# A change to a kernel

A Trainium2 kernel in raw Bass. Each change is traced through the code before it is run; then its result is given, and at the end why.

## The inputs

From the reference program:

~~~python
D_MODEL = 1024
BATCH = 1
SEQ = 256
DEPTH = 1
M_HEADS = 4
M_HEAD_DIM = 128
M_WIDTH = M_HEADS * M_HEAD_DIM
M_CHUNK = 128
CONV_WIDTH = 4
N_HEADS = 8
N_KV_GROUPS = 2
N_REP = N_HEADS // N_KV_GROUPS
N_HEAD_DIM = 64
N_WIDTH = N_HEADS * N_HEAD_DIM
N_KV_WIDTH = N_KV_GROUPS * N_HEAD_DIM
CMP_BLOCK = 32
CMP_STRIDE = 16
CMP_HIDDEN = 2 * N_HEAD_DIM
SEL_BLOCK = 64
SEL_TOPK = 16
WINDOW = 512
NSA_Q_BLOCK = 64
REL_BUCKETS = 32
REL_MAX_DIST = 1024
N_BRANCH = 2
BRANCH_WIDTH = 512
D_FF = -(-8 * D_MODEL // (3 * 256)) * 256
RMS_EPS = 1e-6
BIG = 1e9
IN_SIZES = (M_WIDTH, M_WIDTH, M_WIDTH, M_WIDTH, M_HEADS, M_HEADS,
            N_WIDTH, 6 * N_KV_WIDTH, 3 * N_HEADS, N_BRANCH * D_MODEL)
D_IN_TOTAL = sum(IN_SIZES)
MEM_LEN = 256
EPS = 1e-6
GLA_HEADS = 4
GLA_DK = D_MODEL // 8
GLA_DV = D_MODEL // 4
GLA_GATE_RANK = 16
GLA_GATE_TEMP = 16.0
GLA_CHUNK = 64
DSA_HEADS = 8
DSA_KV_HEADS = 2
DSA_HEAD_DIM = 128
IDX_HEADS = 8
IDX_DIM = 64
IDX_TOPK_MAX = 256
Q_BLOCK = 128
def setup_inputs(seed=0):
    out = dict(first_inputs(seed))
    for name, value in second_inputs(seed + 1).items():
        if name != "x":
            out[name + "_2"] = value
    return out
def setup_inputs(seed=0):
    import zlib
    import numpy as np
    out = dict(_drawn_inputs(seed))
    spreads = {}
    factors = {'g_mlstm_head': 5.229,
     'g_mem_2': 8.0,
     'b_gla_a2_2': 3.368,
     'gla_norm_2': 45.553,
     'dsa_q_norm_2': 38.992,
     'dsa_k_norm_2': 35.07,
     'idx_k_norm_2': 19.335,
     'mem_q_norm_2': 8.0,
     'mem_k_norm_2': 8.0,
     'b_r1_2': 64.0,
     'b_r2_2': 48.096,
     'g_ffn_2': 8.0}
    for name, (base, spread) in spreads.items():
        noise = np.random.default_rng([zlib.crc32(name.encode()), seed]).standard_normal(out[name].shape)
        drawn = base * np.exp(spread * noise) if base else spread * noise
        out[name] = jnp.asarray(drawn.astype(out[name].dtype))
    for name, factor in factors.items():
        out[name] = (out[name] * factor).astype(out[name].dtype)
    return out
~~~

## The kernel

This version passes the check below. Parts that the changes do not touch are left out, as marked.

~~~python
from contextlib import ExitStack
import math
import numpy as np
import concourse.bass as bass
from concourse import mybir
F32 = mybir.dt.float32
F32R = mybir.dt.float32r
ALU = mybir.AluOpType
ACT = mybir.ActivationFunctionType
AX = mybir.AxisListType
P = 128
T = 256
# ... lines 13 to 20 left out
CONV = 4
MH, MD = 4, 128
NH, NG, ND = 8, 2, 64
NREP = NH // NG
CMP_BLOCK, CMP_STRIDE = 32, 16
NCMP = (T - CMP_BLOCK) // CMP_STRIDE + 1
CMP_PAIRS = CMP_BLOCK // 2
# ... lines 28 to 70 left out
def constants():
# ... lines 72 to 75 left out
    after = (i[None, :] > i[:, None]).astype(f)
    t = np.arange(T)
    ends = np.arange(NCMP) * CMP_STRIDE + CMP_BLOCK - 1
    seen = (ends[None, :] <= t[:, None]).astype(f)
    return {
# ... lines 81 to 86 left out
        "c_seen": seen.reshape(TT, P, NCMP).transpose(1, 0, 2).copy(),
# ... lines 88 to 95 left out
    def did(self, *step):
        self.n += 1
        self.plan[step] = self.n
        return self.sem, 1
    def done(self, *step):
        return self.sem, self.plan.get(step, 1)
def program(nc, dram, out, plan):
# ... lines 103 to 114 left out
    ident = sb("ident", [P, P])
# ... lines 116 to 123 left out
    cols = sb("cols", [P, 2, P])
# ... lines 125 to 136 left out
    bank = [ctx.enter_context(nc.psum_tensor(f"bank{b}", [P, 512], F32)) for b in range(8)]
    def place(offset, name, shape, dtype=F32):
        with ExitStack() as into:
            if offset:
                sb("before_" + name, [P, offset // 4], into=into)
            return sb(name, shape, dtype, into=into)
# ... lines 143 to 155 left out
    def col(name, i=0):
        tile, at = ROW[name]
        return cols[:, tile, at + i:at + i + 1]
    KB = 1024
    strip = place(0, "strip", [P, NH, T])
    mixT_hi = place(0, "mixT_hi", [P, KT, T], F32R)
    w_cmp1 = place(8 * KB, "w_cmp1_sb", [P, 2, CMP_PAIRS, P])
    blk = place(24 * KB, "blk", [P, 2, CMP_PAIRS, NG, NCMP])
    cmp_in = place(24 * KB + 3840, "cmp_in", [P, 2, NG, T + 1])
    lg2 = place(8 * KB, "lg2", [P, NREP, T])
    k_tok = place(16 * KB, "k_tok", [P, MH, MD])
    wv = place(18 * KB, "wv", [P, MH, MD + 1])
    c1 = place(18 * KB + 2080, "c1", [P, MH, MD + 1])
    hh = place(18 * KB + 4160, "hh", [P, TT, MH, MD + 1])
    hn = place(18 * KB + 8320, "hn", [P, TT, MH, MD])
    nqT = place(32 * KB, "nqT", [P, 4, T])
    qk_pre = place(36 * KB, "qk_pre", [P, 8, 3 + T])
    ysT_lo = place(36 * KB, "ysT_lo", [P, KT, T], F32R)
    AT = 36 * KB + 8288
    qk = place(AT, "qk", [P, 8, T])
    sig = place(AT + 8 * KB, "sig", [P, 8, T])
    mixT_lo = place(AT + 8 * KB, "mixT_lo", [P, KT, T], F32R)
    AT += 16 * KB
    v1 = place(AT, "v1", [P, TT, MH, MD + 1])
    AT += 4128
    sig_o = place(AT, "sig_o", [P, TT, M_W])
    mix2 = sig_o
    oh_rev = place(AT + 4 * KB, "oh_rev", [BUCKETS + 1, REV])
    rev = place(AT + 4 * KB + 1536, "rev", [NH, REV])
    kT = place(AT + 4 * KB, "kT", [P, 2, NG, T])
    v_sw = place(AT + 8 * KB, "v_sw", [P, TT, 2, N_KV])
    mergeT = place(AT + 10 * KB, "mergeT", [P, 16, T])
    pT = place(AT + 18 * KB, "pT", [P, TT, MH, P])
    yy = place(AT + 22 * KB, "yy", [P, TT, MH, P])
# ... lines 190 to 195 stand in the diff
    sb("below_first", [P, AT // 4], into=first_ctx)
    def one(name, shape, dtype=F32):
        return sb(name, shape, dtype, into=first_ctx)
    rel = one("rel", [BUCKETS + 1, NH])
    seen = one("seen", [P, TT, NCMP])
    w_cmp2k = one("w_cmp2k", [P, 2, ND])
    w_cmp2v = one("w_cmp2v", [P, ND])
    b_small = one("b_small", [P, NSMALL])
    b_vs = one("b_vs", [P, 2, N_KV])
    b_fg = one("b_fg", [P, MH])
    b_conv = one("b_conv", [P, 8])
    gate_in = one("gate_in", [P, TT, NSMALL])
    nsa_gate = one("nsa_gate", [P, TT, 3 * NH])
    fz = one("fz", [P, TT, MH])
    fa = one("fa", [P, TT, MH])
    fe = one("fe", [P, TT, MH])
    lf = one("lf", [P, TT, MH])
    bc = one("bc", [P, 2, TT, MH])
    cc = one("cc", [P, TT, MH])
    cm = one("cm", [P, TT, MH])
    cx = one("cx", [P, MH])
    m1 = one("m1", [P, MH])
    mm = one("mm", [P, TT, MH])
    w_st = one("w_st", [P, 3, MH])
    em = one("em", [P, TT, MH])
# ... lines 221 to 227 stand in the diff
    ec = one("ec", [P, TT, NH, NCMP])
    mc = one("mc", [P, TT, NH])
    sc = one("sc", [P, TT, NH])
    pcT = sig[0:NCMP, :, :].rearrange("p a b -> p (a b)").rearrange("p (t h q) -> p t h q", t=TT, h=NH)
    lg = xn[:, :, :].rearrange("p t (h k) -> p t h k", h=NREP)
    mx = one("mx", [P, 2, NREP])
    sm = one("sm", [P, 2, NREP])
    aT = qk[:, :, :].rearrange("p (b t h) (i q) -> p b t (h i) q", b=2, t=TT, i=2)
    def lg_nsa(u):
        return lg2[:, :, :] if u % 3 == 2 else lg[:, u % 3, :, :]
    first_ctx.close()
    gated = place(0, "gated", [P, 2, T])
    hT = place(2 * KB, "hT", [P, 2, T])
    h_hi, h_lo = (place((4 + 2 * i) * KB, "h_" + n, [P, 2, T], F32R) for i, n in enumerate(("hi", "lo")))
    NSMALL2 = GRANK + IDIM + IH
    R_ = NGRP + NEXP
    small2 = place(8 * KB, "small2", [P, KT, NSMALL2])
    small2_parts = place(8 * KB + 2816, "small2_parts", [P, KT, 2, NSMALL2], F32R)
    small3 = place(8 * KB, "small3", [P, KT, R_])
    EIGHT = [8 * KB + 8448 + 4608 + 8 * KB * i for i in range(11)]
    mem = place(EIGHT[0], "mem", [P, TT, D])
# ... lines 249 to 344 left out
    loads = {n: sem("load_" + n) for n in ("x", "ident", "const", "rows", "rows2", "broadcast", "rel", "small", "cmp", "broadcast2", "rev", "copies", "strip", "twice", "mem", "second",
# ... lines 346 to 352 left out
    setup_pe, setup_vec, setup_act, setup_pool = (count("setup_" + e) for e in ("pe", "vec", "act", "pool"))
    norm_pe, norm_vec, norm_act, norm_pool = (count("norm_" + e) for e in ("pe", "vec", "act", "pool"))
    in1_pe, in1_vec, in1_act = (count("in1_" + e) for e in ("pe", "vec", "act"))
    ml_pe, ml_vec, ml_act, ml_pool = (count("mlstm_" + e) for e in ("pe", "vec", "act", "pool"))
    ns_pe, ns_vec, ns_act, ns_pool = (count("nsa_" + e) for e in ("pe", "vec", "act", "pool"))
# ... lines 358 to 434 left out
    def high(act, end):
        for s in range(split["hi"], end):
# ... lines 437 to 443 left out
            act.activation(HIGHS[HI_SLOT[s]], RAWS[SLOT[s]], ACT.Copy).then_inc(w_hi_ready, 1)
# ... lines 445 to 451 left out
    def split_hi(act, name, j=0):
        high(act, min(SLAB[name] + j + 1 + HI, SLABS))
    def split_lo(vec, name, j=0):
# ... lines 455 to 476 left out
    def slab_tokens(pe, s, operand, ready=None, steps=None):
# ... lines 478 to 484 left out
    def slabs(pe, name, kind, operand, start=0, end=4, ready=None):
        for j in range(start, end):
            slab_in(pe, SLAB[name] + j)
            kind(pe, SLAB[name] + j, operand, ready if j == start else None).then_inc(slab_used, 1)
    def narrow_parts_hi(act, name, src, parts, *ready):
        for w in ready:
            act.wait_ge(*w)
        act.activation(parts[:, :, 0, :], src[:, :, :], ACT.Copy).then_inc(*norm_act.did("narrow", name))
# ... lines 493 to 528 left out
    def norm_scale(vec, name, src, dst=None):
# ... lines 530 to 533 left out
        for t in range(TT):
            vec.tensor_scalar((xn if dst is None else dst)[:, t, :], src[:, t, :], ss[:, 2 + t:3 + t], None, ALU.mult)\
               .then_inc(*norm_vec.did("scale", name, t))
# ... lines 537 to 547 left out
    def turned(act, name, n, dst, gain):
        for k in range(n):
            act.wait_ge(*norm_pe.done("turn", name, k | 1 if k | 1 < n else k))
            act.activation(dst[:, k, :], bank[4 + k // 2][:, (k % 2) * T:(k % 2 + 1) * T], ACT.Copy,
                           scale=gain(k)).then_inc(*norm_act.did("gain", name, k))
# ... lines 553 to 639 left out
    def attend_act(act, name, rstd, store, meanwhile):
        units = units_of(name)
        def exponents(n):
# ... lines 643 to 645 left out
            for h in range(4):
                src = bank[4 + 2 * n + h // 2][:, (h % 2) * T:(h % 2 + 1) * T] if name == "mem" else lg[:, n % 2, h, 0:K]
                act.activation(lg[:, n % 2, h, 0:K], src, ACT.Exp, bias=smx[:, n % 2, h:h + 1],
                               scale=rstd(tt, g)[:, h:h + 1], accum_out=ssm[:, n % 2, h:h + 1])\
# ... lines 650 to 670 left out
    def norm_gain(act, name, gain, hi):
        act.wait_ge(*setup_vec.done("cols", ROW[gain][0]))
# ... lines 673 to 754 left out
    def units_vec(vec, name, between=None, last=None):
# ... lines 756 to 777 left out
    def row_load(eng, name, src, lo=0, hi=P):
        tile, at = ROW[name]
        n = src.shape[0]
        eng.dma_start(rows[at:at + n, tile, lo:hi], src).then_inc(loads["rows2" if tile else "rows"], 16)
# ... lines 782 to 785 left out
    def _(sp):
        sp.dma_start(x[:, :, :], dram["x"][0].rearrange("(t p) d -> p t d", p=P)).then_inc(loads["x"], 16)
# ... lines 788 to 813 left out
        sp.dma_start(rows[at:at + 3, tile, :], vector_rows(b_in[C_KV:C_KV + 3 * N_KV])).then_inc(loads["rows"], 16)
        sp.dma_start(rows[at + 3:at + 4, tile, :], vector_rows(b_in[C_KV + 4 * N_KV:C_KV + 5 * N_KV]))\
            .then_inc(loads["rows"], 16)
# ... lines 817 to 820 left out
        for name, matrix, c, n in STREAM:
# ... lines 822 to 844 left out
            if name == "kv":
                sp.wait_ge(loads["rev"], 16)
                sp.dma_start(dram["rev_copies"], spread(dram["rev"], (0, P), (1, REV))).then_inc(loads["copies"], 16)
                sp.wait_ge(loads["copies"], 16)
                src = bass.AP(tensor=dram["rev_copies"].tensor, offset=P - 1,
                              ap=[[REV - 1, P], [P * REV, NH], [1, T]])
                sp.dma_start(strip[:, :, :], src).then_inc(loads["strip"], 16)
# ... lines 852 to 858 left out
    def _(pool):
# ... lines 860 to 862 left out
        pool.memset(v1[:, :, :, MD:MD + 1], 1.0).then_inc(*setup_pool.did("ones_v"))
# ... lines 864 to 875 left out
        def load(dst, src, name):
            pool.dma_start(dst, src).then_inc(loads[name], 16)
# ... lines 878 to 886 left out
        for j in range(2):
            load(w_cmp1[:, j, :, :], dram["w_cmp1"][0, j].rearrange("(n p) h -> p n h", p=P), "cmp")
        load(w_cmp2k[:, 0, :], dram["w_cmp2"][0, 0], "cmp")
        load(w_cmp2k[:, 1, :], dram["w_cmp2"][0, 0], "cmp")
        load(w_cmp2v[:, :], dram["w_cmp2"][0, 1], "cmp")
        load(seen[:, :, :], dram["c_seen"], "cmp")
        pool.wait_ge(*setup_vec.done("cols", 0))
        pool.wait_ge(loads["twice"], 16 * 4)
        evicted(pool, SLAB["kv"])
        for j in range(2):
            for g in range(NG):
                blocks = spread(cmp_in[:, j, g, 1:], (2, CMP_PAIRS), (CMP_STRIDE, NCMP))
                tile, at = ROW["pe"]
                pe_cols = along(cols[:, tile, at + CMP_PAIRS * j:at + CMP_PAIRS * (j + 1)], NCMP)
                pool.tensor_tensor(blk[:, j, :, g, :], blocks, pe_cols, ALU.add).then_inc(*ns_pool.did("blk", j, g))
# ... lines 902 to 911 left out
    def _(act):
        def load(dst, src, name):
            act.dma_start(dst, src).then_inc(loads[name], 16)
        load(ident[:, :], dram["c_ident"], "ident")
# ... lines 916 to 919 left out
        norm_square(act, "mix", x, (loads["x"], 16))
# ... lines 921 to 925 left out
        narrow_parts_hi(act, "small1", small1, small1_parts, (loads["small"], 32))
# ... lines 927 to 929 left out
        def qk_out(j):
            slab_out(act, "qk", j)
            for n in range(2):
# ... lines 933 to 935 left out
                act.activation(qk[:, m, :], half(SLAB["qk"] + j, n), ACT.Identity, bias=b_conv[:, m:m + 1],
                               scale=col("conv", 8 * (CONV - 1) + m)).then_inc(*half_read(SLAB["qk"] + j))
            split_hi(act, "qk", j)
        def silu(n):
            act.wait_ge(*ml_vec.done("conv", n))
            act.activation(qk[:, n, :], qk[:, n, :], ACT.Silu).then_inc(*ml_act.did("silu", n))
        act.wait_ge(*ml_vec.done("b_conv"))
        qk_out(0)
        act.wait_ge(*setup_vec.done("rev"))
        load(dram["rev"], rev[:, :], "rev")
        act.wait_ge(*ml_vec.done("fa"))
        act.activation(fe[:, :, :], fa[:, :, :], ACT.Exp, scale=-1.0).then_inc(*ml_act.did("fe"))
        act.wait_ge(*ml_act.done("fe"))
        act.activation(fe[:, :, :], fe[:, :, :], ACT.Ln, bias=1.0).then_inc(*ml_act.did("ln"))
# ... lines 950 to 952 left out
        split_hi(act, "nq", 0)
        split_hi(act, "nq", 1)
        for c in range(TT):
            act.wait_ge(*ml_vec.done("yy", c))
            act.activation(yy[:, c, :, :], yy[:, c, :, :], ACT.Exp, scale=-1.0).then_inc(*ml_act.did("yy", c))
        act.wait_ge(*ml_vec.done("w_st"))
        act.activation(w_st[:, :, :], w_st[:, :, :], ACT.Exp).then_inc(*ml_act.did("w_st"))
        act.wait_ge(*ml_vec.done("em"))
        act.activation(em[:, :, :], em[:, :, :], ACT.Exp, scale=-1.0).then_inc(*ml_act.did("em"))
        slab_out(act, "kv", 0)
        s = SLAB["kv"]
        for j in range(2):
            bias = col("b_kv", j)
            act.activation(cmp_in[0:ND, j, 0, 1:T + 1], half(s, j)[0:ND, :], ACT.Identity, bias=bias[0:ND, :])\
               .then_inc(*in1_act.did("cmp0", j))
            act.activation(cmp_in[ND:P, j, 1, 0:T], half(s, j)[ND:P, :], ACT.Identity, bias=bias[ND:P, :])\
               .then_inc(*half_read(s))
        split_hi(act, "kv", 0)
        slab_out(act, "kv", 1)
        act.wait_ge(loads["rev"], 16)
        s = SLAB["kv"] + 1
        for j in range(2):
            bias = col("b_kv", 2 + j)
            act.activation(kT[0:ND, j, 0, :], half(s, j)[0:ND, :], ACT.Identity, bias=bias[0:ND, :])\
               .then_inc(*in1_act.did("k0", j))
            act.activation(kT[ND:P, j, 1, :], half(s, j)[ND:P, :], ACT.Identity, bias=bias[ND:P, :])\
               .then_inc(*half_read(s))
        evicted(act, SLAB["kv"] + 1)
        for dst, src in ((cmp_in[ND:P, :, 0, 0:T], cmp_in[0:ND, :, 0, 1:T + 1]),
                         (cmp_in[0:ND, :, 1, 1:T + 1], cmp_in[ND:P, :, 1, 0:T]),
                         (kT[ND:P, :, 0, :], kT[0:ND, :, 0, :]), (kT[0:ND, :, 1, :], kT[ND:P, :, 1, :])):
            act.dma_start(dst, src).then_inc(loads["twice"], 16)
        split_hi(act, "kv", 1)
        for n in range(4):
            silu(n)
        split_hi(act, "kv", 2)
# ... lines 989 to 1004 stand in the diff
        for n, b in enumerate((6, 4)):
            act.wait_ge(*ml_pe.done("c1", n))
            act.activation(c1[:, 2 * n:2 * n + 2, :], pair(b), ACT.Copy).then_inc(*ml_act.did("c1", n))
        for c, banks in enumerate(((5, 7), (6, 4))):
            for n, b in enumerate(banks):
                act.wait_ge(*ml_pe.done("num", c, n))
                act.activation(hh[:, c, 2 * n:2 * n + 2, :], pair(b), ACT.Copy).then_inc(*ml_act.did("num", c, n))
        evicted(act, SLAB["vo"] + 3)
        act.activation(sig_o[:, :, :], sig_o[:, :, :], ACT.Sigmoid).then_inc(*ml_act.did("sig_o"))
        def merge_gate(j):
            slab_out(act, "merge", j)
            for n in range(2):
                act.activation(mergeT[:, 2 * j + n, :], half(SLAB["merge"] + j, n), ACT.Identity,
                               bias=col("b_merge", 2 * j + n)).then_inc(*half_read(SLAB["merge"] + j))
            if j < 3:
                split_hi(act, "merge", j)
        merge_gate(0)
        act.wait_ge(*ns_vec.done("lc"))
        act.activation(ec[:, :, :, :], lc[:, :, :, :], ACT.Exp).then_inc(*ns_act.did("ec"))
        merge_gate(1)
        for k in range(4):
            act.wait_ge(*ml_pe.done("yT", k // 2))
            act.activation(ysT_hi[:, k, :], bank[2 + k // 2][:, (k % 2) * T:(k % 2) * T + T], ACT.Copy,
                           scale=col("g_head", k)).then_inc(*ml_act.did("yT", k))
        def compressed_turned(*which):
            for n in which:
                act.wait_ge(*ns_pe.done("pcT", n))
                act.activation(pcT[:, n // 2, (n % 2) * 4:(n % 2) * 4 + 4, :],
                               bank[PC_BANK[n]][0:NCMP, :].rearrange("p (h q) -> p h q", h=4),
                               ACT.Copy).then_inc(*ns_act.did("pcT", n))
        def exponents(u):
            K = (u // 4 + 1) * P
            act.wait_ge(*ns_vec.done("mx", u))
            for n in range(NREP):
                act.activation(lg_nsa(u)[:, n, 0:K], lg_nsa(u)[:, n, 0:K], ACT.Exp, bias=mx[:, u % 2, n:n + 1],
                               accum_out=sm[:, u % 2, n:n + 1])\
                   .then_inc(*(ns_act.did("exp", u) if n == NREP - 1 else ns_act.did("exp_", u, n)))
        exponents(0)
        merge_gate(2)
        for u in range(8):
# ... lines 1045 to 1053 left out
            for kt in range(tt + 1):
                act.wait_ge(*ns_pe.done("aT", u, kt))
                if kt == 0 and u >= 2:
                    act.wait_ge(*ns_pe.done("av", u // 2 - 1))
                act.activation(aT[:, br, kt, :, :], bank[6 + kt][:, :].rearrange("p (h q) -> p h q", h=NREP),
                               ACT.Copy).then_inc(*ns_act.did("aT", u, kt))
            split_hi(act, "merge", FILL.get(u, 2))
            if u in (4, 7):
                t = u // 7
                act.wait_ge(*ns_pe.done("av", 2 * t + 1))
                act.activation(ysT_hi[:, 4:8, t * P:t * P + P],
                               bank[2 + t][:, :].rearrange("p (h q) -> p h q", h=4),
                               ACT.Copy).then_inc(*ns_act.did("yT", t))
# ... lines 1067 to 1071 left out
        for j in range(4):
            if j < 3:
                split_hi(act, "branch", j)
            act.wait_ge(*mix_vec.done("mix", j))
            act.activation(mixT_hi[:, 2 * j:2 * j + 2, :].rearrange("p n t -> p (n t)"), mix2[:, 0, :], ACT.Copy)\
               .then_inc(*mix_act.did("hi", j))
            split_hi(act, "branch", j)
        for j in range(2):
            split_hi(act, "out", j)
# ... lines 1081 to 1089 left out
        def in_ffn(e):
            if e == 2:
                norm_square(act, "mem", mem, (loads["mem"], 16))
                narrow_parts_hi(act, "small2", small2, small2_parts, (loads["narrow"], 32))
        def after_ffn():
            norm_gain(act, "mem", "g_mem", memT_hi)
            for b in (2, 3):
                slab_out(act, "ffn", 3 * (FF // SW) - 1)
                act.activation(x[:, 1, (b % 2) * 512:(b % 2 + 1) * 512], bank[b][:, :], ACT.Copy)\
# ... lines 1099 to 1102 left out
        def mem_out(start, end):
            for j in range(start, end):
                slab_out(act, "memkv", j)
                for t in range(TT):
                    act.activation((mk if j < 4 else mv)[:, t, (j % 4) * SW:(j % 4 + 1) * SW],
                                   half(SLAB["memkv"] + j, t), ACT.Copy).then_inc(*half_read(SLAB["memkv"] + j))
                split_hi(act, "memkv", j)
        def gqk_out(start, end):
            for j in range(start, end):
                slab_out(act, "gqk", j)
                for n in range(2):
                    act.activation(gqk[:, 2 * j + n, :], half(SLAB["gqk"] + j, n), ACT.Copy)\
                       .then_inc(*half_read(SLAB["gqk"] + j))
                split_hi(act, "gqk", j)
        def tokens_out(name, dst, start, end, first=0):
            for j in range(start, end):
                slab_out(act, name, j)
                for t in range(TT):
                    act.activation(dst[:, t, (j - first) * SW:(j - first + 1) * SW], half(SLAB[name] + j, t), ACT.Copy)\
                       .then_inc(*half_read(SLAB[name] + j))
                split_hi(act, name, j)
        def iq_out(j):
            slab_out(act, "iq", j)
            for n in range(2):
                act.activation(iqT[:, 2 * j + n, :], half(SLAB["iq"] + j, n), ACT.Copy)\
                   .then_inc(*half_read(SLAB["iq"] + j))
            split_hi(act, "iq", j)
# ... lines 1130 to 1186 left out
        act.activation(lz[:, :, :], lz[:, :, :], ACT.Exp, scale=-1.0).then_inc(*b2_act.did("lz"))
# ... lines 1188 to 1197 left out
        def gate_exponents():
            for t in range(TT):
                act.wait_ge(*b2_pe.done("cum", t))
                act.activation(cum[:, :, t * P:(t + 1) * P], bank[4 + t][:, :].rearrange("p (h q) -> p h q", h=GH),
                               ACT.Copy).then_inc(*b2_act.did("cum", t))
            act.wait_ge(*b2_act.done("cum", 1))
            act.activation(ex[:, :, :], cum[:, :, :], ACT.Exp, scale=1 / GTEMP).then_inc(*b2_act.did("ex", 0))
            act.activation(ki[:, :, :], cum[:, :, :], ACT.Exp, scale=-1 / GTEMP).then_inc(*b2_act.did("ex", 1))
# ... lines 1206 to 1218 left out
        act.activation(ex[:, :, :], cum[:, :, :], ACT.Exp, scale=1 / GTEMP).then_inc(*b2_act.did("ex", 2))
# ... lines 1220 to 1272 left out
        def raw_high(lo, hi):
            act.activation(x_hi[:, :, lo:hi], x[:, :, lo:hi], ACT.Copy).then_inc(*moe_act.did("x_hi", hi))
# ... lines 1275 to 1279 left out
        def raw_turned(j):
            act.wait_ge(*moe_pe.done("turn", j))
            for k in (2 * j, 2 * j + 1):
                act.activation(xT_raw[:, k, :], bank[4 + j][:, (k % 2) * T:(k % 2 + 1) * T], ACT.Copy,
                               scale=col("g_ffn2", k)).then_inc(*moe_act.did("xT", k))
# ... lines 1285 to 1322 left out
        for u in range(NU):
# ... lines 1324 to 1338 left out
            if u == 1:
                for k in range(KT):
                    act.wait_ge(*moe_pe.done("gather_over"))
                    act.activation(xgo[0][:, k, :], bank[6 + k // 4][:, (k % 4) * P:(k % 4 + 1) * P], ACT.Copy,
                                   scale=col("g_ffn2", k)).then_inc(*moe_act.did("over", k))
            if 4 <= u < 4 + NT:
                act.wait_ge(*moe_pe.done("onehotT", u - 4))
                act.activation(onehotT[:, u - 4, :], bank[3][:, 0:T], ACT.Copy).then_inc(*moe_act.did("onehotT", u - 4))
# ... lines 1347 to 1350 left out
    def _(vec):
        tt_, ts_, stt_ = vec.tensor_tensor, vec.tensor_scalar, vec.scalar_tensor_tensor
        def columns(tile):
            vec.wait_ge(*setup_pe.done("cols", tile))
            vec.tensor_copy(cols[:, tile, 0:NROWS[tile]], bank[2 + tile][:, 0:NROWS[tile]])\
               .then_inc(*setup_vec.did("cols", tile))
# ... lines 1357 to 1362 left out
        vec.wait_ge(*setup_vec.done("cols", 0))
        tile, at = ROW["conv"]
        at_b = ROW["b_qk"][1]
        tt_(b_conv[:, :], cols[:, tile, at + 8 * (CONV - 1):at + 8 * CONV], cols[:, tile, at_b:at_b + 8], ALU.mult)\
            .then_inc(*ml_vec.did("b_conv"))
        vec.wait_ge(*in1_pe.done("small"))
        vec.wait_ge(loads["broadcast"], 16 * 3)
# ... lines 1370 to 1380 left out
        vec.tensor_copy(rev[:, :], bank[3][0:NH, 0:REV]).then_inc(*setup_vec.did("rev"))
        def conv(n):
            vec.wait_ge(*in1_act.done("qk_pre", n))
            for j in range(CONV - 1):
                w = cols[:, ROW["conv"][0], ROW["conv"][1] + 8 * j + n:ROW["conv"][1] + 8 * j + n + 1]
# ... lines 1386 to 1394 left out
        vec.wait_ge(*ml_act.done("ln"))
# ... lines 1396 to 1400 left out
        vec.wait_ge(*ml_pe.done("bc"))
# ... lines 1402 to 1409 left out
        for c in range(TT):
            vec.wait_ge(*ml_pe.done("crow", c))
            vec.wait_ge(loads["const"], 16 * 3)
# ... lines 1413 to 1434 left out
        for j in range(2):
            slab_out(vec, "nq", j)
            s = SLAB["nq"] + j
            for n in range(2):
                ts_(nqT[:, 2 * j + n, :], half(s, n), col("b_nq", 2 * j + n), ND ** -0.5,
# ... lines 1440 to 1444 left out
        for c in range(TT):
            vec.wait_ge(*ml_pe.done("mrow", c))
# ... lines 1447 to 1449 left out
                ins.then_inc(*(ml_vec.did("yy", c) if h == MH - 1 else ml_vec.did("yy_", c, h)))
        conv(7)
        split_lo(vec, "kv", 0)
        split_lo(vec, "kv", 1)
        vec.wait_ge(loads["broadcast2"], 16 * 3)
        slab_out(vec, "kv", 2)
        s = SLAB["kv"] + 2
        for t in range(TT):
            tt_(v_sw[:, t, :, :], half(s, t).rearrange("p (a n) -> p a n", a=2), b_vs[:, :, :], ALU.add)\
                .then_inc(*half_read(s))
        split_lo(vec, "kv", 2)
        def vo_out(j):
            slab_out(vec, "vo", j)
            s = SLAB["vo"] + j
            for t in range(TT):
                if j < 2:
                    dst = v1[:, t, 2 * j:2 * j + 2, 0:MD]
                    src = half(s, t).rearrange("p (h d) -> p h d", h=2)
                    b = b_vo[:, j * SW:(j + 1) * SW].rearrange("p (h d) -> p h d", h=2)
                else:
                    dst, src = sig_o[:, t, (j - 2) * SW:(j - 1) * SW], half(s, t)
                    b = b_vo[:, j * SW:(j + 1) * SW]
# ... lines 1472 to 1495 stand in the diff
            for i in range(2):
                h = 2 * n + i
                stt_(hh[:, 1, h, :], bank[b][:, i * (MD + 1):(i + 1) * (MD + 1)], w_st[:, 1, h:h + 1],
                     hh[:, 1, h, :], ALU.mult, ALU.add).then_inc(*ml_vec.did("hh", h))
        vec.wait_ge(*ml_act.done("em"))
        vec.wait_ge(*ml_vec.done("hh", 3))
        for c in range(TT):
            stt_(den[:, c, :], hh[:, c, :, MD], -1.0, hh[:, c, :, MD], ALU.mult, ALU.max).then_inc(*ml_vec.did("abs", c))
            tt_(yy[:, c, :, :], hh[:, c, :, 0:MD], hh[:, c, :, 0:MD], ALU.mult).then_inc(*ml_vec.did("hsq", c))
        vec.wait_ge(*ml_vec.done("abs", 1))
        tt_(den[:, :, :], den[:, :, :], em[:, :, :], ALU.max).then_inc(*ml_vec.did("den", 1))
        for c in range(TT):
            vec.wait_ge(*ml_vec.done("hsq", c))
            vec.tensor_reduce(hss[:, c, :], yy[:, c, :, :], AX.X, ALU.add).then_inc(*ml_vec.did("ssq", c))
        vec.wait_ge(*ml_vec.done("den", 1))
        vec.reciprocal(den[:, :, :], den[:, :, :]).then_inc(*ml_vec.did("rden"))
        vec.wait_ge(*ml_vec.done("rden"))
        vec.wait_ge(*ml_vec.done("ssq", 1))
        stt_(hss[:, :, :], hss[:, :, :], 1.0 / MD, den[:, :, :], ALU.mult, ALU.mult).then_inc(*ml_vec.did("var_"))
        vec.wait_ge(*ml_vec.done("var_"))
        tt_(hss[:, :, :], hss[:, :, :], den[:, :, :], ALU.mult).then_inc(*ml_vec.did("var2"))
# ... lines 1517 to 1520 left out
        tt_(den[:, :, :], den[:, :, :], hss[:, :, :], ALU.mult).then_inc(*ml_vec.did("scale"))
        vec.wait_ge(*ml_vec.done("scale"))
        vec.wait_ge(*ml_act.done("sig_o"))
        for c in range(TT):
            for h in range(MH):
                stt_(hn[:, c, h, :], hh[:, c, h, 0:MD], den[:, c, h:h + 1], sig_o[:, c, h * MD:(h + 1) * MD],
                     ALU.mult, ALU.mult).then_inc(*(ml_vec.did("ym", c) if h == MH - 1 else ml_vec.did("ym_", c, h)))
        def top(u):
            tt, g = u // 4, u // 2 % 2
            K = (tt + 1) * P
            if u >= 3:
                vec.wait_ge(*ns_pe.done("aT", u - 3, (u - 3) // 4))
            if u >= 2:
                vec.wait_ge(*ns_act.done("exp", u - 2))
            vec.wait_ge(*ns_pe.done("lg", u))
            for odd in range(2):
                for i in range(2):
                    n = 2 * odd + i
                    vec.tensor_tensor_reduce(lg_nsa(u)[:, n, 0:K], bank[4 + odd][:, i * K:(i + 1) * K],
                                             strip[:, g * NREP + 2 * i + odd, T - K:T], 1.0, MARK, ALU.add, ALU.max,
                                             mx[:, u % 2, n:n + 1])\
                       .then_inc(*(ns_vec.did("lg", u) if n == 3 else ns_vec.did("lg_", u, n)))
            vec.wait_ge(*ns_vec.done("lg", u))
            ts_(mx[:, u % 2, :], mx[:, u % 2, :], -1.0, None, ALU.mult).then_inc(*ns_vec.did("mx", u))
        vec.wait_ge(loads["strip"], 16)
        vec.wait_ge(*setup_pool.done("unseen"))
        vec.wait_ge(*ns_pe.done("lc"))
        for t in range(TT):
            n, at = CMP_SEEN[t], T - (t + 1) * P + CMP_BLOCK - 1
            for odd in range(2):
                tt_(lc[:, t, odd::2, 0:n],
                    bank[6 + odd][:, t * NREP * NCMP:(t + 1) * NREP * NCMP]
                    .rearrange("p (h c) -> p h c", h=NREP)[:, :, 0:n],
                    strip[:, odd::2, at:at + (n - 1) * CMP_STRIDE + 1:CMP_STRIDE], ALU.add)\
                    .then_inc(*ns_vec.did("lc_", t, odd))
        vec.wait_ge(*ns_vec.done("lc_", 1, 1))
        vec.tensor_reduce(mc[:, :, :], lc[:, :, :, :], AX.X, ALU.max).then_inc(*ns_vec.did("mc"))
        vec.wait_ge(*ns_vec.done("mc"))
        flat = lc[:, :, :, :].rearrange("p t h c -> p (t h) c")
        tt_(flat, flat, along(mc[:, :, :].rearrange("p t h -> p (t h)"), NCMP), ALU.subtract)\
            .then_inc(*ns_vec.did("lc"))
        top(0)
        vec.wait_ge(*ns_act.done("ec"))
        vec.wait_ge(loads["cmp"], 16 * 6)
        for t in range(TT):
            tt_(ec[:, t, :, :], ec[:, t, :, :], spread(seen[:, t, :], (0, NH), (1, NCMP)), ALU.mult)\
                .then_inc(*ns_vec.did("ec_", t))
        vec.wait_ge(*ns_vec.done("ec_", 1))
        vec.tensor_reduce(sc[:, :, :], ec[:, :, :, :], AX.X, ALU.add).then_inc(*ns_vec.did("sc"))
        vec.wait_ge(*ns_vec.done("sc"))
        ts_(sc[:, :, :], sc[:, :, :], 1e-30, None, ALU.max).then_inc(*ns_vec.did("sc1"))
        vec.wait_ge(*ns_vec.done("sc1"))
        vec.reciprocal(sc[:, :, :], sc[:, :, :]).then_inc(*ns_vec.did("sc2"))
        vec.wait_ge(*ns_vec.done("sc2"))
        vec.wait_ge(*ns_act.done("gate"))
        gates = nsa_gate[:, :, :].rearrange("p t (h b) -> p t h b", b=3)
        tt_(sc[:, :, :], sc[:, :, :], gates[:, :, :, 0], ALU.mult).then_inc(*ns_vec.did("sc3"))
        vec.wait_ge(*ns_vec.done("sc3"))
        flat = ec[:, :, :, :].rearrange("p t h c -> p (t h) c")
        tt_(flat, flat, along(sc[:, :, :].rearrange("p t h -> p (t h)"), NCMP), ALU.mult)\
            .then_inc(*ns_vec.did("pc"))
        split_lo(vec, "merge", 1)
        for k in range(4):
            vec.wait_ge(*ml_act.done("yT", k | 1))
            stt_(ysT_lo[:, k, :], bank[2 + k // 2][:, (k % 2) * T:(k % 2) * T + T], col("g_head", k),
                 ysT_hi[:, k, :].bitcast(F32), ALU.mult, ALU.subtract).then_inc(*ml_vec.did("yT", k))
        def nsa_low(tt):
            vec.wait_ge(*ns_act.done("yT", tt))
            tt_(ysT_lo[:, 4:8, tt * P:tt * P + P], bank[2 + tt][:, :].rearrange("p (h q) -> p h q", h=4),
                ysT_hi[:, 4:8, tt * P:tt * P + P].bitcast(F32), ALU.subtract).then_inc(*ns_vec.did("yT", tt))
        for u in range(8):
# ... lines 1592 to 1598 left out
            vec.wait_ge(*ns_act.done("exp", u))
            vec.reciprocal(sm[:, u % 2, :], sm[:, u % 2, :]).then_inc(*ns_vec.did("rs", u))
            vec.wait_ge(*ns_vec.done("rs", u))
            tt_(sm[:, u % 2, :].rearrange("p (o i) -> p o i", o=2), sm[:, u % 2, :].rearrange("p (o i) -> p o i", o=2),
                gates[:, tt, g * NREP:(g + 1) * NREP, 1 + br].rearrange("p (i o) -> p o i", o=2), ALU.mult)\
                .then_inc(*ns_vec.did("gs", u))
            vec.wait_ge(*ns_vec.done("gs", u))
            tt_(l, l, along(sm[:, u % 2, :], K), ALU.mult).then_inc(*ns_vec.did("p", u))
# ... lines 1607 to 1652 left out
        vec.wait_ge(loads["g_fin"], 16)
        for t in range(TT):
            vec.wait_ge(*norm_vec.done("scale", "final", t))
# ... lines 1656 to 1695 left out
        vec.wait_ge(loads["second"], 16 * 5)
# ... lines 1697 to 1896 left out
        vec.wait_ge(loads["router"], 48)
# ... lines 1898 to 1902 left out
        def first_best(value, best_, one):
# ... lines 1904 to 1907 left out
            ins = tt_(one, r_key[:, :, :], along(r_s[:, 7, :], 4), ALU.is_equal)
# ... lines 1909 to 1999 left out
    def _(pe):
        mm_ = pe.matmul
        pe.wait_ge(loads["ident"], 16)
        def columns(tile):
            n = NROWS[tile]
            pe.wait_ge(loads["rows2" if tile else "rows"], 16 * ROW_LOADS[tile])
            pe.transpose(bank[2 + tile][:, 0:n], rows[0:n, tile, :], ident[0:n, 0:n])\
              .then_inc(*setup_pe.did("cols", tile))
        columns(0)
        norm_turn(pe, "mix")
        x_parts = (xT_hi, xT_lo)
        slabs(pe, "qk", slab_rows, x_parts, 0, 1, parted(pe, "mix"))
        narrow_product(pe, "small1", bank[4], small1_parts, x_parts, NSMALL).then_inc(*in1_pe.did("small"))
        pe.wait_ge(loads["rel"], 16 * 3)
        mm_(bank[3][0:NH, 0:REV], rel[:, :], oh_rev[:, :], start=True, stop=True).then_inc(*setup_pe.did("rev"))
        slabs(pe, "qk", slab_rows, x_parts, 1, 2)
        pe.wait_ge(*setup_vec.done("rev"))
        columns(1)
        slabs(pe, "qk", slab_rows, x_parts, 2, 3)
        pe.wait_ge(*setup_pool.done("ones"))
        pe.wait_ge(*ml_vec.done("lf"))
        pe.wait_ge(loads["const"], 16 * 3)
        mm_(bank[4][:, 0:8], tri[:, :], lf[:, :, :].rearrange("p t h -> p (t h)"), start=True, stop=True)
        mm_(bank[4][:, 8:16], ones[:, :], lf[:, :, :].rearrange("p t h -> p (t h)"), start=True, stop=True)\
            .then_inc(*ml_pe.did("bc"))
        slabs(pe, "qk", slab_rows, x_parts, 3, 4)
        pe.wait_ge(*ml_vec.done("cc"))
        for c in range(TT):
            for h in range(MH):
                ins = mm_(bank[5 + c][:, h * P:(h + 1) * P], spread(cc[:, c, h:h + 1], (0, P)), ident[:, :],
                          start=True, stop=True)
            ins.then_inc(*ml_pe.did("crow", c))
        slabs(pe, "nq", slab_rows, x_parts, 0, 2)
        pe.wait_ge(*ml_vec.done("mm", 1))
        for c in range(TT):
            pe.wait_ge(*ml_vec.done("masked", c))
            for h in range(MH):
                ins = mm_(bank[5 + c][:, h * P:(h + 1) * P], spread(mm[:, c, h:h + 1], (0, P)), ident[:, :],
                          start=True, stop=True)
            ins.then_inc(*ml_pe.did("mrow", c))
# ... lines 2040 to 2075 stand in the diff
        for n, b in enumerate((6, 4)):
            for i in range(2):
                ins = mm_(bank[b][:, i * E1:(i + 1) * E1], k_tok[:, 2 * n + i, :], wv[:, 2 * n + i, :],
                          start=True, stop=True)
            ins.then_inc(*ml_pe.did("c1", n))
        for c, banks in enumerate(((5, 7), (6, 4))):
            for n, b in enumerate(banks):
                if c:
                    pe.wait_ge(*ml_act.done("c1", n))
                for i in range(2):
                    h = 2 * n + i
                    ins = mm_(bank[b][:, i * E1:(i + 1) * E1], pT[:, c, h, :], v1[:, c, h, :], start=True, stop=True)
                ins.then_inc(*ml_pe.did("num", c, n))
        for n, b in enumerate((5, 7)):
            pe.wait_ge(*ml_act.done("num", 0, n))
            for i in range(2):
                h = 2 * n + i
                ins = mm_(bank[b][:, i * E1:(i + 1) * E1], qk[:, h, P:T], c1[:, h, :], start=True, stop=True)
            ins.then_inc(*ml_pe.did("inter", n))
        slabs(pe, "merge", slab_rows, x_parts, 0, 1)
        pe.wait_ge(*ml_act.done("num", 1, 1))
        pe.wait_ge(*ml_vec.done("hh", 3))
        evicted(pe, SLAB["nq"] + 1)
        for t in range(TT):
            for h in range(NH):
                lo, at = ND * (h % 2), (t * NREP + h // 2) * NCMP
                ins = mm_(bank[6 + h % 2][:, at:at + NCMP], nqT[lo:lo + ND, h // 2, t * P:(t + 1) * P],
                          kcT[lo:lo + ND, (h // NREP) * NCMP:(h // NREP + 1) * NCMP], start=True, stop=True)
        ins.then_inc(*ns_pe.did("lc"))
        slabs(pe, "merge", slab_rows, x_parts, 1, 2)
        pe.wait_ge(*ml_vec.done("ym", 1))
        for k in range(4):
            for t in range(TT):
                at = (k % 2) * T + t * P
                ins = pe.transpose(bank[2 + k // 2][:, at:at + P], hn[:, t, k, :], ident[:, :])
            if k % 2:
                ins.then_inc(*ml_pe.did("yT", k // 2))
        pe.wait_ge(loads["twice"], 16 * 4)
        evicted(pe, SLAB["kv"] + 2)
        def compressed_turn(*which):
            pe.wait_ge(*ns_vec.done("pc"))
            for n in which:
                if n == 3:
                    pe.wait_ge(*ml_vec.done("yT", 3))
                if n == 2:
                    pe.wait_ge(*ns_act.done("pcT", 0))
                for i in range(4):
                    ins = pe.transpose(bank[PC_BANK[n]][0:NCMP, i * P:(i + 1) * P],
                                       ec[:, n // 2, (n % 2) * 4 + i, :], ident[:, :])
                ins.then_inc(*ns_pe.did("pcT", n))
        def logits(u):
            tt, g, br = u // 4, u // 2 % 2, u % 2
            K = (tt + 1) * P
            if u:
                pe.wait_ge(*ns_vec.done("lg", u - 1))
            for i in range(2):
                for odd in range(2):
                    h = g * NREP + 2 * i + odd
                    ins = mm_(bank[4 + odd][:, i * K:(i + 1) * K],
                              nqT[odd * ND:(odd + 1) * ND, h // 2, tt * P:(tt + 1) * P],
                              kT[odd * ND:(odd + 1) * ND, br, g, 0:K], start=True, stop=True)
            ins.then_inc(*ns_pe.did("lg", u))
        def values(n):
            tt, g = n // 2, n % 2
            pe.wait_ge(*ns_act.done("pcT", 2 * tt + 1))
            pe.wait_ge(*ns_act.done("aT", 2 * n + 1, tt))
            if n == 0:
                pe.wait_ge(*ml_vec.done("yT", 3))
            dst = [bank[2 + tt][odd * ND:(odd + 1) * ND, g * T:(g + 1) * T] for odd in range(2)]
            for odd in range(2):
                mm_(dst[odd], vc[:, g, :], pcT[:, tt, g * NREP + odd:(g + 1) * NREP:2, :], start=True, stop=False)
            for b in range(2):
                for kt in range(tt + 1):
                    for odd in range(2):
                        ins = mm_(dst[odd], v_sw[:, kt, b, g * ND:(g + 1) * ND],
                                  aT[:, b, kt, 2 * odd:2 * odd + 2, :], start=False, stop=(b == 1 and kt == tt))
            ins.then_inc(*ns_pe.did("av", n))
# ... lines 2153 to 2166 left out
        slabs(pe, "merge", slab_rows, x_parts, 2, 3)
        for u in range(8):
# ... lines 2169 to 2171 left out
            else:
                pe.wait_ge(*ns_vec.done("lg", u))
# ... lines 2174 to 2177 left out
            if u in FILL:
                slabs(pe, "merge", slab_rows, x_parts, FILL[u], FILL[u] + 1)
# ... lines 2180 to 2183 left out
            pe.wait_ge(*ns_vec.done("p", u))
            for kt in range(tt + 1):
                if u == 0:
                    pe.wait_ge(*ns_act.done("pcT", 1))
                elif kt <= (u - 1) // 4:
                    pe.wait_ge(*ns_act.done("aT", u - 1, kt))
                elif u == 4:
                    pe.wait_ge(*ns_act.done("pcT", 2))
                for i in range(NREP):
                    ins = pe.transpose(bank[6 + kt][:, i * P:(i + 1) * P], lg_nsa(u)[:, i, kt * P:(kt + 1) * P],
                                       ident[:, :])
                ins.then_inc(*ns_pe.did("aT", u, kt))
        values(3)
        pe.wait_ge(*ns_vec.done("yT", 1))
# ... lines 2198 to 2203 left out
        for steps in (early, [(0, 6), (0, 7)] + [(1, k) for k in range(KT)]):
            for s in (SLAB["out"], SLAB["out"] + 1):
                if steps is early:
                    slab_in(pe, s)
                ins = slab_tokens(pe, s, (mixT_hi, mixT_lo), lambda k: pe.wait_ge(*mix_vec.done("low", k // 2)), steps)
                if steps is not early:
                    ins.then_inc(slab_used, 1)
        slabs(pe, "out", slab_tokens, (mixT_hi, mixT_lo), 2, 4)
# ... lines 2212 to 2221 left out
        narrow_product(pe, "small2", bank[2], small2_parts, x_parts, NSMALL2).then_inc(*b2_pe.did("narrow"))
# ... lines 2223 to 2232 left out
        pe.wait_ge(loads["second"], 16 * 5)
# ... lines 2234 to 2354 left out
        for steps in (early, [(0, 6), (0, 7)] + [(1, k) for k in range(KT)]):
            for s in (SLAB["out2"], SLAB["out2"] + 1):
                if steps is early:
                    slab_in(pe, s)
                ins = slab_tokens(pe, s, (merged_hi, merged_lo), lambda k: pe.wait_ge(*b2_vec.done("merged_lo", k // 2)),
# ... lines 2360 to 2380 left out
        pe.wait_ge(loads["router"], 48)
# ... lines 2382 to 2483 left out
def kernel(**inputs):
# ... lines 2485 to 2489 left out
    for _ in range(2):
# ... lines 2491 to 2493 left out
        dram["rev"] = nc.dram_tensor("rev_rows", [NH, REV], F32, kind="Internal").ap()
# ... lines 2495 to 2499 left out
~~~

## The check

Each version is built for the chip and then run in the instruction-level simulator with its race detector on. The run must end, and the outputs must be finite and agree with the reference within bounds. A version can fail by a data race, a semaphore race, a deadlock, NaN or inf, wrong values, a read of memory that it has not written, or a refusal by the build. The simulator fills memory that was never written with NaN and refuses most reads of bytes that still belong to an earlier tile.

## Change 1, to the kernel above

~~~diff
--- before.py
+++ after.py
@@ -190,6 +190,8 @@
     b_vo = place(AT + 26 * KB, "b_vo", [P, 2 * M_W])
     ysT_hi = place(AT + 26 * KB, "ysT_hi", [P, KT, T], F32R)
     NSMALL = 8 + 3 * NH
+    hid_s = place(AT + 30 * KB, "hid_s", [NG * NCMP, 2, P])
+    hid_t = place(AT + 31 * KB, "hid_t", [NG * NCMP, 2, P])
     small1 = place(AT + 34 * KB, "small1", [P, KT, NSMALL])
     small1_parts = place(AT + 35 * KB, "small1_parts", [P, KT, 2, NSMALL], F32R)
     AT += 37 * KB
@@ -221,7 +223,6 @@
     den = one("den", [P, TT, MH])
     hss = one("hss", [P, TT, MH])
     hid = one("hid", [P, 2, NG * NCMP])
-    hid_s = one("hid_s", [P, 2, NG * NCMP])
     kcT = one("kcT", [P, NG * NCMP])
     vc = one("vc", [NCMP, NG, ND])
     lc = one("lc", [P, TT, NH, NCMP])
@@ -989,16 +990,16 @@
         for n in range(4, 8):
             silu(n)
         split_hi(act, "vo", 0)
+        split_hi(act, "vo", 1)
         act.wait_ge(*ns_pe.done("hid"))
-        act.activation(hid_s[:, :, :], bank[4][:, 0:2 * NG * NCMP].rearrange("p (j n) -> p j n", j=2),
+        act.activation(hid_s[:, :, :], bank[3][0:NG * NCMP, 0:2 * P].rearrange("p (j n) -> p j n", j=2),
                        ACT.Sigmoid).then_inc(*ns_act.did("hid_s"))
         act.wait_ge(*in1_vec.done("gate_in"))
         act.activation(nsa_gate[:, :, :], gate_in[:, :, 8:32], ACT.Sigmoid).then_inc(*ns_act.did("gate"))
-        split_hi(act, "vo", 1)
-        split_hi(act, "vo", 2)
         act.wait_ge(*ml_pe.done("k_tok"))
         act.activation(k_tok[:, :, :], bank[5][:, :].rearrange("p (h d) -> p h d", h=MH),
                        ACT.Copy, scale=MD ** -0.5).then_inc(*ml_act.did("k_tok"))
+        split_hi(act, "vo", 2)
         split_hi(act, "vo", 3)
         def pair(b):
             return bank[b][:, 0:2 * (MD + 1)].rearrange("p (h d) -> p h d", h=2)
@@ -1472,24 +1473,27 @@
                 tt_(dst, src, b, ALU.add).then_inc(*half_read(s))
             split_lo(vec, "vo", j)
         vo_out(0)
-        vec.wait_ge(*ns_act.done("hid_s"))
-        tt_(hid[:, :, :], hid_s[:, :, :], bank[4][:, 0:2 * NG * NCMP].rearrange("p (j n) -> p j n", j=2), ALU.mult)\
-            .then_inc(*ns_vec.did("hid"))
         vo_out(1)
-        vec.wait_ge(*ns_pe.done("kcT"))
-        vec.tensor_copy(kcT[:, :], bank[5][:, 0:NG * NCMP]).then_inc(*ns_vec.did("kcT"))
-        vec.tensor_copy(vc[:, :, :], bank[5][0:NCMP, 128:128 + NG * ND].rearrange("p (g d) -> p g d", g=NG))\
-           .then_inc(*ns_vec.did("vc"))
         for c, b in enumerate((4, 7)):
             vec.wait_ge(*ml_act.done("yy", c))
             vec.wait_ge(*ml_pe.done("st", c))
             stt_(pT[:, c, :, :], yy[:, c, :, :], MD ** -0.5, bank[b][:, :].rearrange("p (h j) -> p h j", h=MH),
                  ALU.mult, ALU.mult).then_inc(*ml_vec.did("pT", c))
+        vec.wait_ge(*ns_act.done("hid_s"))
+        tt_(hid_t[:, :, :], hid_s[:, :, :], bank[3][0:NG * NCMP, 0:2 * P].rearrange("p (j n) -> p j n", j=2), ALU.mult)\
+            .then_inc(*ns_vec.did("hid_t"))
         vec.wait_ge(*ml_act.done("w_st"))
         evicted(vec, SLAB["vo"] + 1)
         tt_(wv[:, :, :], v1[:, 0, :, :], along(w_st[:, 0, :], MD + 1), ALU.mult).then_inc(*ml_vec.did("wv"))
         vo_out(2)
+        vec.wait_ge(*ns_pe.done("hidT"))
+        vec.tensor_copy(hid[:, :, :], bank[2][:, 0:2 * NG * NCMP].rearrange("p (j n) -> p j n", j=2))\
+           .then_inc(*ns_vec.did("hid"))
         vo_out(3)
+        vec.wait_ge(*ns_pe.done("kcT"))
+        vec.tensor_copy(kcT[:, :], bank[3][:, 0:NG * NCMP]).then_inc(*ns_vec.did("kcT"))
+        vec.tensor_copy(vc[:, :, :], bank[3][0:NCMP, 128:128 + NG * ND].rearrange("p (g d) -> p g d", g=NG))\
+           .then_inc(*ns_vec.did("vc"))
         for n, b in enumerate((5, 7)):
             vec.wait_ge(*ml_pe.done("inter", n))
             vec.wait_ge(*ml_act.done("num", 1, n))
@@ -2040,36 +2044,40 @@
         slabs(pe, "kv", slab_rows, x_parts, 0, 2)
         slabs(pe, "kv", slab_tokens, x_parts, 2, 3)
         slabs(pe, "vo", slab_tokens, x_parts, 0, 1)
-        pe.wait_ge(loads["cmp"], 16 * 6)
-        pe.wait_ge(*ns_pool.done("blk", 1, 1))
+        slabs(pe, "vo", slab_tokens, x_parts, 1, 2)
         pe.wait_ge(*ml_vec.done("bc"))
-        for j in range(2):
-            for n in range(CMP_PAIRS):
-                ins = mm_(bank[4][:, j * NG * NCMP:(j + 1) * NG * NCMP], w_cmp1[:, j, n, :],
-                          blk[:, j, n, :, :].rearrange("p g c -> p (g c)"),
-                          start=(n == 0), stop=(n == CMP_PAIRS - 1))
-        ins.then_inc(*ns_pe.did("hid"))
-        slabs(pe, "vo", slab_tokens, x_parts, 1, 2)
-        pe.wait_ge(*ns_vec.done("hid"))
         pe.wait_ge(*ml_vec.done("yy", 1))
-        mm_(bank[5][:, 0:NG * NCMP], w_cmp2k[:, :, :].rearrange("p a d -> p (a d)"), hid[:, 0, :],
-            start=True, stop=True)
-        for g in range(NG):
-            ins = mm_(bank[5][0:NCMP, 128 + g * ND:128 + (g + 1) * ND], hid[:, 1, g * NCMP:(g + 1) * NCMP],
-                      w_cmp2v[:, :], start=True, stop=True)
-        ins.then_inc(*ns_pe.did("kcT"))
         pe.wait_ge(*ml_act.done("silu", 7))
         for c, b in enumerate((4, 7)):
             for h in range(MH):
                 ins = mm_(bank[b][:, h * P:(h + 1) * P], qk[:, 4 + h, c * P:(c + 1) * P], qk[:, h, c * P:(c + 1) * P],
                           start=True, stop=True)
             ins.then_inc(*ml_pe.did("st", c))
-        slabs(pe, "vo", slab_tokens, x_parts, 2, 3)
-        pe.wait_ge(*ns_vec.done("vc"))
+        pe.wait_ge(loads["cmp"], 16 * 6)
+        pe.wait_ge(*ns_pool.done("blk", 1, 1))
+        pe.wait_ge(*setup_vec.done("cols", 1))
+        for j in range(2):
+            for n in range(CMP_PAIRS):
+                ins = mm_(bank[3][0:NG * NCMP, j * P:(j + 1) * P], blk[:, j, n, :, :].rearrange("p g c -> p (g c)"),
+                          w_cmp1[:, j, n, :], start=(n == 0), stop=(n == CMP_PAIRS - 1))
+        ins.then_inc(*ns_pe.did("hid"))
         for h in range(MH):
             ins = pe.transpose(bank[5][:, h * P:(h + 1) * P], qk[:, 4 + h, 0:P], ident[:, :])
         ins.then_inc(*ml_pe.did("k_tok"))
+        slabs(pe, "vo", slab_tokens, x_parts, 2, 3)
+        pe.wait_ge(*ns_vec.done("hid_t"))
+        for j in range(2):
+            ins = pe.transpose(bank[2][:, j * NG * NCMP:(j + 1) * NG * NCMP], hid_t[:, j, :],
+                               ident[0:NG * NCMP, 0:NG * NCMP])
+        ins.then_inc(*ns_pe.did("hidT"))
         slabs(pe, "vo", slab_tokens, x_parts, 3, 4)
+        pe.wait_ge(*ns_vec.done("hid"))
+        mm_(bank[3][:, 0:NG * NCMP], w_cmp2k[:, :, :].rearrange("p a d -> p (a d)"), hid[:, 0, :],
+            start=True, stop=True)
+        for g in range(NG):
+            ins = mm_(bank[3][0:NCMP, 128 + g * ND:128 + (g + 1) * ND], hid[:, 1, g * NCMP:(g + 1) * NCMP],
+                      w_cmp2v[:, :], start=True, stop=True)
+        ins.then_inc(*ns_pe.did("kcT"))
         pe.wait_ge(*ml_act.done("k_tok"))
         pe.wait_ge(*ml_vec.done("wv"))
         E1 = MD + 1
~~~

### Trace

1. The hunks in order.
 - Layout: `hid_s` and a new `hid_t`, both [30, 2, 128], are placed at AT+30 KB and AT+31 KB.
 - `one(...)` list: the old `hid_s` [P, 2, 30] is removed.
 - Scalar queue: `split_hi "vo",1` moves before the wait on `hid`; the sigmoid reads bank 3 [0:30, 0:256]; `split_hi "vo",2` moves after `k_tok`.
 - Vector queue: `pT` comes earlier; `hid_t` is formed from bank 3; `hid` becomes a copy of bank 2; `kcT` and `vc` are read from bank 3 after `vo_out(3)`.
 - Tensor queue: vo 1, `st`, then `hid` with operands swapped into bank 3, `k_tok`, vo 2, new `hidT` transposes into bank 2, vo 3, `kcT` in bank 3. The waits on `ns_vec "vc"` and on the old position of `"hid"` are removed, and a wait on `setup_vec "cols",1` is added.

2. Shapes. `NCMP = (256-32)//16+1 = 15`, so NG*NCMP = 30. The stationary operand is `blk[:, j, n, :, :]` as [128, 30], g and c being contiguous; the moving operand is `w_cmp1[:, j, n, :]`, [128, 128]. The output is [30, 128] in `bank[3][0:30, j*128:...]`. Trip j=0, n=0 starts, n=7 accumulates, n=15 stops; j=1 starts afterwards at columns 128..255. Its start clears the written-bits of the whole bank, but group j=0 is already finished, and the PSUM page says that only bits are cleared, not data. The values are the transpose of the old `hid`.

3. Is the transpose back correct? `hid_t[:, j, :]` is [30, 128] and `ident[0:30, 0:30]` matches it, giving [128, 30] at bank 2 columns 0..29 and 30..59. The copy `bank[2][:, 0:60]` viewed as (j n) with j=2 fills `hid[:, 0, :]` and `hid[:, 1, :]`. `kcT` then uses `hid[:, 0, :]` with [128, 128] weights and writes [128, 30]; `vc` writes [15, 64] twice at columns 128..255 of bank 3. These do not overlap.

4. Operand rules. `hid_t` takes one SBUF input and one PSUM input, both starting at partition 0. The Trainium skill's PSUM page allows VectorE one PSUM tensor input, and there is only one. All are F32. No GpSimd operand is in PSUM.

5. SBUF placement. `b_vo` is 1024*4 = 4 KB, AT+26 to AT+30. `mergeT` is 16 KB from AT+10 and ends at AT+26. `hid_s` and `hid_t` take 1 KB each, AT+30 to AT+32, and `small1` begins at AT+34. The only printed overlap is `ysT_hi`, AT+26 to AT+34, in rows k=4 and 5. Could those rows be written too early? Rows 4:8 are written by `ysT_hi[:, 4:8, ...]` at u=4, after `ns_pe.done("av", 1)`. That comes after `hidT` on the same `ns_pe` count, and `hidT` waited on `hid_t`, whose instruction was the reader of `hid_s`. Rows 0..3 end at AT+30. This closes.

6. First writes of the new names: `hid_s` is fully written on 30 partitions by the sigmoid and read after `ns_act.done("hid_s")`. `hid_t` is fully written by Vector and read after `ns_vec.done("hid_t")`. `hid` is written on 128 partitions and read after `ns_vec.done("hid")`. No unwritten read appears.

7. Bank 3. Earlier users are `rev` and `columns(1)`. The tensor queue waited on `setup_vec "rev"` before `columns(1)`, and now waits on `("cols", 1)` before `hid`. Next, Scalar reads after `hid`, Vector reads after `hid_s`, and `kcT` is written after `ns_vec.done("hid")`, a higher count than `hid_t`. No two engines meet there.

8. Bank 2. Its earlier reader was `columns(0)` on Vector, covered by the later `setup_vec ("cols", 1)` count. `hidT` follows that wait, and Vector reads after `ns_pe.done("hidT")`. Do slab products use banks 2 or 3? The body of `half` is left out; `merge` slabs run through `half` while `values(n)` holds partial sums in `bank[2 + tt]`, which speaks against it.

9. Banks 4, 5, 7. `st` writes bank 4 after `ml_vec "bc"` and bank 7 as before. `k_tok` writes bank 5, whose last reader is `yy` for c=0, covered by `ml_vec "yy",1`. The dropped `vc` wait was needed there only because `kcT` lived in bank 5. `c1` writes bank 4 after `wv`, which is above `pT` on `ml_vec`.

10. `w_cmp1` spans 8 to 24 KB, and `k_tok` (16 KB) and `wv` (18 KB) overwrite it. Scalar writes `k_tok` after its waits on `hid` and on `k_tok`. Vector writes `wv` after `hid_s`, which waited on `hid`. `hh`, reaching to 26,720 bytes, overlaps `blk` from 24,576, but is written after `num`, later than `hid` on the tensor queue. All are ordered.

11. Can the queues deadlock? Tensor does vo 1 with splits made before Scalar's wait on `hid`. `st` needs `silu 7`, ahead of `split_hi "vo",0`, and `yy 1`. `hid` then needs loads and Pool. Scalar passes `hid`, `gate` and `k_tok`, then `split_hi "vo",2`; `k_tok` precedes vo 2 on the tensor queue. Vector passes `vo_out(1)`, `pT`, `hid_t`, `wv`, then `vo_out(2)`. Tensor's vo 2 needs its splits, issued at the latest by the calls named `vo,1`, on Scalar before the wait on `hid` and on Vector in `vo_out(1)`. `hidT` needs only `hid_t`. Vector's `hid` needs `hidT`, already past vo 2. Vo 3 needs its splits, made at the latest by `split_lo "vo",2`, before Vector's wait on `hidT`. `kcT` needs `hid`, ahead of `vo_out(3)`. No cycle appears; the slot waits inside `high` and `split_lo` are left out.

12. `columns(1)` on Vector is in omitted lines, but it feeds the wait in step 7. The tensor queue issued its transpose before slab qk 2 and does not hold it behind any new event.

13. The removed wait on `ns_vec "vc"`: who now orders the `kcT` read in the `lc` matmuls? The tensor queue waits on `ml_vec.done("hh", 3)`. On Vector, `kcT` and `vc` are issued before the `hh` instructions, several instructions apart, but they increment another semaphore. Is that enough? The Trainium skill, on the VectorE queue, states strict FIFO, and its VectorE page says one intervening DVE op already removes the stale read on one engine. Completion of `hh 3` therefore follows that of `kcT`. For `vc`, the wait on `ns_vec.done("pc")` in `compressed_turn` gives a higher count on the same semaphore, if that call precedes `values`; otherwise the FIFO argument holds as well.

14. The same argument covers bank 3 next being overwritten by the `yT` transposes: they wait for `ml_vec "ym",1`, later on Vector than the `vc` copy that reads bank 3. Bank 2's reader is covered by `ns_vec "hid"`.

15. Semaphore values come from `plan`, filled on a first build pass, so reordering `did` calls renumbers both sides. Each named wait still has one `did`: `hid_t`, `hidT`, `hid`, `kcT`. The `vc` increment has no waiter, which is harmless.

16. Weighing: values, shapes, space and ordering all close on printed lines. The riskiest access is the `lc` read of `kcT` without its own semaphore, closed by `pe.wait_ge(*ml_vec.done("hh", 3))` and in-order Vector completion. A remaining doubt is the unseen bank map of `half`. The forecast is that the version passes.

Verdict before the run: it passes the check (chance of passing: 80 in 100).

### Result

The version passed the check. It also gave the right result on a Trainium2 chip.

## Why change 1 passed

A near version failed with a data race:

~~~text
RaceCondition: Single-core race (core 0)
WRITE(k_tok) without proper synchronization with prior op WRITE(w_cmp1_sb) that updates load_cmp to 32, but this WRITE only waited on load_cmp >= 0. The prior op is SDMA packets on SWDGE queue 0 (qPoolDynamic) engines 0,1,2,3,4,5,6,7,8,9,10,11,12,13,14,15 (#18 on engine 0).
Prior Instruction I-500 :  PL DMACopy out=[dt.float32@w_cmp1_sb_set+2048:[[4096, 128], [128, 16], [1, 128]]] in=[dt.float32@in_w_cmp1_set+262144:[[128, 128], [16384, 16], [1, 128]]] queue=qPoolDynamic mode=Copy oob_is_err=True cce_op=AluOpType.bypass single_packet=False ant_dge_precooked=False  update:S[load_cmp]+=16
[cut]
~~~

From that version to this one (the hunks that bear on the fault; 2 others are left out):

~~~diff
--- before.py
+++ after.py
@@ -991,7 +991,4 @@
             silu(n)
         split_hi(act, "vo", 0)
-        act.wait_ge(*ml_pe.done("k_tok"))
-        act.activation(k_tok[:, :, :], bank[5][:, :].rearrange("p (h d) -> p h d", h=MH),
-                       ACT.Copy, scale=MD ** -0.5).then_inc(*ml_act.did("k_tok"))
         split_hi(act, "vo", 1)
         act.wait_ge(*ns_pe.done("hid"))
@@ -1000,4 +997,7 @@
         act.wait_ge(*in1_vec.done("gate_in"))
         act.activation(nsa_gate[:, :, :], gate_in[:, :, 8:32], ACT.Sigmoid).then_inc(*ns_act.did("gate"))
+        act.wait_ge(*ml_pe.done("k_tok"))
+        act.activation(k_tok[:, :, :], bank[5][:, :].rearrange("p (h d) -> p h d", h=MH),
+                       ACT.Copy, scale=MD ** -0.5).then_inc(*ml_act.did("k_tok"))
         split_hi(act, "vo", 2)
         split_hi(act, "vo", 3)
@@ -1479,11 +1480,10 @@
             stt_(pT[:, c, :, :], yy[:, c, :, :], MD ** -0.5, bank[b][:, :].rearrange("p (h j) -> p h j", h=MH),
                  ALU.mult, ALU.mult).then_inc(*ml_vec.did("pT", c))
-        vo_out(1)
+        vec.wait_ge(*ns_act.done("hid_s"))
+        tt_(hid_t[:, :, :], hid_s[:, :, :], bank[3][0:NG * NCMP, 0:2 * P].rearrange("p (j n) -> p j n", j=2), ALU.mult)\
+            .then_inc(*ns_vec.did("hid_t"))
         vec.wait_ge(*ml_act.done("w_st"))
         evicted(vec, SLAB["vo"] + 1)
         tt_(wv[:, :, :], v1[:, 0, :, :], along(w_st[:, 0, :], MD + 1), ALU.mult).then_inc(*ml_vec.did("wv"))
-        vec.wait_ge(*ns_act.done("hid_s"))
-        tt_(hid_t[:, :, :], hid_s[:, :, :], bank[3][0:NG * NCMP, 0:2 * P].rearrange("p (j n) -> p j n", j=2), ALU.mult)\
-            .then_inc(*ns_vec.did("hid_t"))
         vo_out(2)
         vec.wait_ge(*ns_pe.done("hidT"))
@@ -2053,8 +2054,4 @@
                           start=True, stop=True)
             ins.then_inc(*ml_pe.did("st", c))
-        for h in range(MH):
-            ins = pe.transpose(bank[5][:, h * P:(h + 1) * P], qk[:, 4 + h, 0:P], ident[:, :])
-        ins.then_inc(*ml_pe.did("k_tok"))
-        slabs(pe, "vo", slab_tokens, x_parts, 1, 2)
         pe.wait_ge(loads["cmp"], 16 * 6)
         pe.wait_ge(*ns_pool.done("blk", 1, 1))
@@ -2065,4 +2062,7 @@
                           w_cmp1[:, j, n, :], start=(n == 0), stop=(n == CMP_PAIRS - 1))
         ins.then_inc(*ns_pe.did("hid"))
+        for h in range(MH):
+            ins = pe.transpose(bank[5][:, h * P:(h + 1) * P], qk[:, 4 + h, 0:P], ident[:, :])
+        ins.then_inc(*ml_pe.did("k_tok"))
         slabs(pe, "vo", slab_tokens, x_parts, 2, 3)
         pe.wait_ge(*ns_vec.done("hid_t"))
~~~

The weak place is the overlay. `w_cmp1` covers 8 to 24 KB, and its j=1 half covers 16 to 24 KB. `k_tok` (16 to 18 KB) and `wv` (18,432 to 20,496 bytes) lie in that half.

The Tensor queue waits `loads["cmp"], 16 * 6` (96) before the `hid` matmuls, the readers of `w_cmp1`. Scalar waits `ns_pe.done("hid")` before it writes `k_tok`, so both the loading DMA and the reads are behind it. Vector reaches `wv` only after `ns_act.done("hid_s")`, which rests on the same wait.

The near version wrote `k_tok` above the `hid` wait, and its `k_tok` transposes stood above the `loads["cmp"]` wait. Nothing then ordered the write after the load. The message names that pair: the second load (`w_cmp1_sb_set+2048`, 2048 floats or 8 KB in, `load_cmp` to 32) against WRITE(k_tok), which had waited for 0. Its `wv` also stood above the `hid_s` wait; the same hazard there is likely, as the printed message does not show it.

The deciding rule comes from the message and the code: a write over aliased bytes must be ordered after the earlier DMA, here by a wait chain from it. The Trainium skill's DMA page agrees that data has landed only at the full count.

The trace in hindsight. Step 10 decided it: it found `k_tok` and `wv` over `w_cmp1` and closed both through `hid`. It never named the DMA write of `w_cmp1` or the wait for 96, the half on which the near version failed; step 11 says only that "`hid` then needs loads and Pool". Step 16 ranked the `lc` read of `kcT` as riskiest instead.

Steps 8, 9, 11 and 12 rest partly on left-out lines: the banks of `half`, the `yy` reads, the slab waits and `HI`, and `columns(1)` on Vector.

Steps 13 and 14 infer completion order across two Vector semaphores from FIFO order and one measured case. The detector accepted it and the chip run gave the right result, which is no guarantee. The run also settles the doubts over bank use and deadlock.

To carry over. When reordering moves a write into a buffer placed over a DMA-loaded one, follow the wait chain back to the load's full semaphore count as well as to the last reader of the loaded data.
